# A change to a kernel

A Trainium2 kernel in raw Bass. Each change is traced through the code before it is run; then its result is given, and at the end why.

## The inputs

From the reference program:

~~~python
D_MODEL = 1024
BATCH = 1
SEQ = 256
DEPTH = 1
HEAD_DIM = 64
BRANCH_W = D_MODEL // 4
N_BRANCH = 4
N_HEADS = BRANCH_W // HEAD_DIM
SC_K = 3
SB_BLOCK = 128
SSM_GROUPS = 2
SSM_STATE = 64
SSM_CONV_K = 4
SSM_CHUNK = 256
SSM_CONV_DIM = BRANCH_W + 2 * SSM_GROUPS * SSM_STATE
MOBA_BLOCK = 256
MOBA_TOPK = 3
MOBA_QCHUNK = 128
SEQ_MULTIPLE = 256
FFN_HIDDEN = ((8 * D_MODEL + 3 * 256 - 1) // (3 * 256)) * 256
RMS_EPS = 1e-6
W_A_IN = 3 * BRANCH_W
W_B_IN = 3 * BRANCH_W
W_C_IN = BRANCH_W + SSM_CONV_DIM + N_HEADS
W_D_IN = 3 * BRANCH_W
W_G_IN = N_BRANCH * D_MODEL
IN_SPLITS = [W_A_IN, W_A_IN + W_B_IN, W_A_IN + W_B_IN + W_C_IN,
             W_A_IN + W_B_IN + W_C_IN + W_D_IN]
N_IN = W_A_IN + W_B_IN + W_C_IN + W_D_IN + W_G_IN
DEPTH_2 = 2
N_MIXERS = 2
RET_HEADS = 4
RET_QK_DIM = D_MODEL // RET_HEADS
RET_V_DIM = 2 * RET_QK_DIM
RET_QK_WIDTH = RET_HEADS * RET_QK_DIM
RET_V_WIDTH = RET_HEADS * RET_V_DIM
RET_IN_WIDTH = 2 * RET_QK_WIDTH + 2 * RET_V_WIDTH
def setup_inputs(seed=0):
    out = dict(first_inputs(seed))
    for name, value in second_inputs(seed + 1).items():
        if name != "x":
            out[name + "_2"] = value
    return out
def setup_inputs(seed=0):
    import zlib
    import numpy as np
    out = dict(_drawn_inputs(seed))
    spreads = {}
    factors = {}
    for name, (base, spread) in spreads.items():
        noise = np.random.default_rng([zlib.crc32(name.encode()), seed]).standard_normal(out[name].shape)
        drawn = base * np.exp(spread * noise) if base else spread * noise
        out[name] = __import__('jax').numpy.asarray(drawn.astype(out[name].dtype))
    for name, factor in factors.items():
        out[name] = (out[name] * factor).astype(out[name].dtype)
    return out
~~~

## The kernel

This version passes the check below. Parts that the changes do not touch are left out, as marked.

~~~python
from contextlib import ExitStack
import numpy as np
import concourse.bass as bass
from concourse import mybir
F32 = mybir.dt.float32
F32R = mybir.dt.float32r
BF16 = mybir.dt.bfloat16
I32 = mybir.dt.int32
ACT = mybir.ActivationFunctionType
ALU = mybir.AluOpType
AX = mybir.AxisListType
P = 128
S = 256
TT = S // P
D = 1024
KD = D // P
NH = 4
HD = 64
BW = 256
FF = 2816
NE = 8
FE = 3584
# ... lines 23 to 31 left out
PARAMS = {}
# ... lines 33 to 71 left out
FF_PAIRS = FF // (2 * P)
FF_ROWS = FF // (2 * P)
TILES = FE // (4 * P)
HC = FE // P
# ... lines 76 to 79 left out
RET = FF1 + 2 * FF_PAIRS + FF_ROWS
# ... lines 81 to 99 left out
class Order:
    def __init__(self, engine, sem):
        self.engine, self.sem, self.n = engine, sem, 0
    def done(self, instruction):
        instruction.then_inc(self.sem, 1)
        self.n += 1
        return self.n
    def wait(self, n=None):
        self.engine.wait_ge(self.sem, self.n if n is None else n)
class Kernel:
    def __init__(self, nc, ctx):
        self.nc, self.ctx = nc, ctx
        self.at = 16512
        self.sem = Signals(nc, ctx)
# ... lines 114 to 119 left out
    def place(self, name, shape, dtype=F32, at=None):
        size = int(np.prod(shape[1:])) * mybir.dt.size(dtype)
        if at is None:
            at = self.at
            self.at += -(-size // 32) * 32
        return self.nc.alloc_sbuf_tensor_at(name, shape, dtype, offset=at)
    def region(self, size):
        at = self.at
        self.at += size
        return at
    def allocate(self):
        place = self.place
        self.raw = place("raw", [P, NRAW, SLAB])
# ... lines 133 to 138 stand in the diff
        self.consts = place("consts", [P, NCONST])
        self.stage = place("stage", [P, NSTAGE])
        self.small = place("small", [P, 96])
        self.zero = place("zero", [P, P], BF16)
        self.eps = place("eps", [P, 1])
        self.junk = place("junk", [P, 1])
        self.root = place("root", [P, TT])
        self.ra = ra = self.region(24 * 2 * S * 4)
# ... lines 147 to 152 left out
        self.ps = self.ctx.enter_context(self.nc.psum_tensor("ps", [P, 8, 512], F32))
        self.rstd = self.ps[:, 7, S:2 * S]
        self.x_rows = place("x_rows", [P, TT, D], at=ra)
        self.out_rows = place("out_rows", [P, TT, D], at=ra)
        self.u = place("u", [P, 24, S], at=ra)
        self.y_hi = place("y_hi", [P, KD, S], F32R, at=rb)
        self.y_lo = place("y_lo", [P, KD, S], F32R, at=rb + KD * S * 4)
        self.zb = place("sb_scores", [P, NSTAGE], at=ra + 24576)
        self.sb = place("sb_softplus", [P, NSTAGE], at=ra + 24576 + 6144)
        self.zd = place("moba_scores", [P, NSTAGE], at=ra + 24576 + 12288)
        self.pd = place("moba_turned", [P, NSTAGE], at=ra + 24576 + 18432)
# ... lines 164 to 168 left out
        self.tri = place("ssm_steps", [P, NSTAGE], at=ra + 18 * 1024)
# ... lines 170 to 174 left out
        self.merged = place("merged", [P, KD, S], at=ra + 6144)
        self.m_hi = place("m_hi", [P, KD, S], F32R, at=ra + 24576)
        self.m_lo = place("m_lo", [P, KD, S], F32R, at=ra + 24576 + 8192)
        self.ff_hi = place("ff_hi", [P, FF // P, S], F32R, at=ra)
        self.ff_lo = place("ff_lo", [P, FF // P, S], F32R, at=ra + FF // P * S * 4)
        self.ff_silu = place("ff_silu", [P, 3, 2 * S], at=rb)
        self.ff_act = place("ff_act", [P, 3, 2 * S], at=rb + 6144)
        self.ret_q = place("ret_q", [P, KD, S], at=ra)
        self.ret_k = place("ret_k", [P, KD, S], at=ra + 8192)
        self.ret_v = place("ret_v", [P, TT, 2 * D], at=ra + 16384)
        self.ret_g = place("ret_g", [P, 2 * KD, S], at=ra + 32768)
# ... lines 186 to 188 left out
        self.ret_y_hi = place("ret_y_hi", [P, 2 * KD, S], F32R, at=ra)
        self.ret_y_lo = place("ret_y_lo", [P, 2 * KD, S], F32R, at=rb)
        self.ret_normed = place("ret_normed", [P, TT, 2 * BW], at=rd)
        self.fft = place("fft_features", [P, KD, 2 * S], at=ra)
        self.fft_hi = place("fft_hi", [P, KD, S], F32R, at=rb)
        self.fft_lo = place("fft_lo", [P, KD, S], F32R, at=rb + KD * S * 4)
        self.rows_hi = place("rows_hi", [P, TT, D], F32R, at=rb)
        self.rows_lo = place("rows_lo", [P, TT, D], F32R, at=rb + TT * D * 4)
        at = ra + 32768
        self.routing = {}
        for n in ("logit", "score", "first", "rest", "second", "gate", "chosen"):
            self.routing[n] = place("route_" + n, [P, TT, NE], at=at)
            at += TT * NE * 4
        self.gates = place("gates_of", [P, TT, NE + 1], at=at)
        self.places = place("place_of", [P, TT, NE + 1], at=at + 96)
        self.total = place("chosen_total", [P, NE + 1], at=at + 192)
# ... lines 205 to 220 stand in the diff
        at, _ = PARAMS[name]
        return self.params[:, at + i:at + i + n]
    def const(self, name, n=None):
        at, width = CONSTS[name]
        return self.consts[:, at:at + (n or width)]
    def slots(self, slot0):
        at = CONSTS["slot"][0] + slot0
# ... lines 228 to 234 left out
def flat(a):
    return a[:, :, :].rearrange("p k s -> p (k s)")
# ... lines 237 to 246 left out
def banks(k, first, n=3):
    return k.ps[:, first:first + n, :].rearrange("p b n -> p (b n)")
# ... lines 249 to 252 left out
def expert_slabs(gate_w, up_w, down_w):
# ... lines 254 to 257 left out
    for e in range(NE):
        hidden = lambda w, f: [w[:, e * KD + 4 * half:e * KD + 4 * half + 4, f * 4 * P:(f + 1) * 4 * P] for half in range(2)]
        back = lambda f: [down[:, e * HC + f * 4 + 2 * j:e * HC + f * 4 + 2 * j + 2, :] for j in range(2)]
# ... lines 261 to 291 left out
def sync_loads(k, sync, x, lasting):
    sync.dma_start(k.consts[:, :], lasting).then_inc(k.sem["consts_landed"], 16)
    rows = x.rearrange("a (t p) d -> p (a t) d", p=P)
    for half in range(2):
        c = slice(half * D // 2, (half + 1) * D // 2)
        sync.dma_start(k.x_rows[:, :, c], rows[:, :, c]).then_inc(k.sem[f"x_landed{half}"], 16)
# ... lines 298 to 304 left out
    sem = k.sem
# ... lines 306 to 320 left out
    pe.matmul(out, w_hi, x_hi, start=start, stop=False, **kw)
    pe.matmul(out, w_hi, x_lo, start=False, stop=False, **kw)
    return pe.matmul(out, w_lo, x_hi, start=False, stop=stop, **kw)
def clear_banks(k, pe, which):
    for b in which:
        pe.matmul(k.ps[:, b, :].rearrange("p (a n) -> p a n", n=P), k.zero[:, :],
                  k.zero[:, :].unsqueeze(1).to_broadcast([P, 4, P]), start=True, stop=True)
def tensor_features(k, pe, bank):
    hi, lo = tensor_slab(k, pe)
    hi, lo = (a.rearrange("p (k n) -> p k n", k=KD) for a in (hi, lo))
# ... lines 331 to 335 left out
    mm.then_inc(k.sem["slab_used"], 1)
def tensor_first_features(k, pe, bank, norm):
    hi, lo = tensor_slab(k, pe)
    hi, lo = (a.rearrange("p (k n) -> p k n", k=KD) for a in (hi, lo))
# ... lines 340 to 348 left out
    mm.then_inc(k.sem["slab_used"], 1)
def tensor_norm(k, pe, norm):
    sem, ps = k.sem, k.ps[:, 7, :]
# ... lines 352 to 355 left out
        mm = pe.matmul(ps[:, t:t + 1], k.sq[:, 0, t * P:(t + 1) * P], k.const("ones", 1), start=True, stop=True)
# ... lines 357 to 359 left out
        mm = pe.matmul(ps[:, S + t * P:S + (t + 1) * P], k.spread[:, t, :], k.const("ident"), start=True, stop=True)
    mm.then_inc(sem["rstd_spread"], 1)
def tensor_sum(k, pe, r, i, y_hi, y_lo, last):
    hi, lo = tensor_slab(k, pe)
    hi, lo = (a.rearrange("p (k n) -> p k n", k=2) for a in (hi, lo))
    pairs = [(c, f) for c in range(2) for f in range(KD)] if not last else \
        [(c, 2 * b + f) for b in range(4) for c in range(2) for f in range(2)]
    for c, f in pairs:
        mm = stationary_pair(pe, k.ps[:, SUM_BANK[r] + f // 2, f % 2 * S:(f % 2 + 1) * S],
                             hi[:, c, f * P:(f + 1) * P], lo[:, c, f * P:(f + 1) * P],
                             y_hi[:, 2 * i + c, :], y_lo[:, 2 * i + c, :], False, False, skip_group_check=True)
        if last and c == 1 and f % 2 and f < KD - 1:
            mm.then_inc(k.sem["sum_done"], 1)
    mm.then_inc(k.sem["slab_used"], 1)
def tensor_start(k, pe):
    sem, ps = k.sem, k.ps
# ... lines 376 to 410 left out
        mm = pe.matmul(out[:, P:S], values[:, 1, h * HD:(h + 1) * HD], tail(weights, h), start=False, stop=True)
# ... lines 412 to 420 left out
def tensor_branch(k, pe, place):
    hi, lo = tensor_slab(k, pe)
    hi, lo = (a.rearrange("p (k n) -> p k n", k=2) for a in (hi, lo))
# ... lines 424 to 432 left out
    mm.then_inc(k.sem["slab_used"], 1)
def tensor_mixers(k, pe):
    sem, ps, u, order = k.sem, k.ps, k.u, k.tensor_order
# ... lines 436 to 448 left out
        mm = pe.matmul(tail(banks(k, 0), h), key[:, P:S], q[:, P:S], start=True, stop=True)
# ... lines 450 to 459 left out
        mm = pe.matmul(wide(banks(k, 3), h), q[:, P:S], key, start=True, stop=True)
# ... lines 461 to 467 left out
        mm = pe.matmul(tail(banks(k, 0), h), k.const("suffix"), tail(k.sb, h), start=True, stop=True)
# ... lines 469 to 487 left out
        mm = pe.matmul(wide(banks(k, 0), h)[:, P:S], k.const("ones"), tail(k.tri, h), start=False, stop=True)
# ... lines 489 to 496 left out
        mm = pe.matmul(ps[:, 3 + g, S:W3], b[:, P:S], c[:, P:S], start=True, stop=True)
# ... lines 498 to 507 left out
        mm = pe.matmul(ps[:, 0, c * S:(c + 1) * S], k.const("ones"), u[:, 12 + c, :], start=True, stop=True)
# ... lines 509 to 529 left out
def tensor_feed_forward(k, pe, which):
    sem, norm, r = k.sem, (NORM2, FFN0)[which], (1, 3)[which]
    done = which * FF_PAIRS
# ... lines 533 to 548 left out
def tensor_retention(k, pe):
    sem, ps = k.sem, k.ps
    tensor_norm(k, pe, FINAL1)
    tensor_norm(k, pe, MIX0)
    for h in range(NH):
# ... lines 554 to 560 left out
        for c in range(2):
            if h:
                pe.wait_ge(sem["ret_copied"], 4 * (h - 1) + c + 1)
            hi, lo = tensor_slab(k, pe)
            hi, lo = (a.rearrange("p (k n) -> p k n", k=KD) for a in (hi, lo))
# ... lines 566 to 571 left out
            mm.then_inc(sem["slab_used"], 1)
# ... lines 573 to 614 left out
def tensor_fourier(k, pe):
    sem, ps = k.sem, k.ps
# ... lines 617 to 640 left out
    clear_banks(k, pe, range(4, 8))
# ... lines 642 to 644 left out
def tensor_route(k, pe):
    sem, ps = k.sem, k.ps
# ... lines 647 to 653 left out
    for t in range(TT):
        for half in range(2):
            for c in range(4):
                mm = pe.transpose(ps[:, 2 * t + half, c * P:(c + 1) * P], k.h32[:, 4 * half + c, t * P:(t + 1) * P], k.const("ident"))
            mm.then_inc(sem["rows_turned"], 1)
    chosen = k.routing["chosen"]
    pe.wait_ge(sem["chosen"], 1)
    pe.matmul(ps[:, 6, 0:NE], k.const("before"), chosen[:, 0, :], start=True, stop=True)
    pe.matmul(ps[:, 6, NE:2 * NE], k.const("ones"), chosen[:, 0, :], start=True, stop=False)
# ... lines 663 to 700 stand in the diff
def tensor_give_back(k, pe, e):
    for f in range(KD):
        out = k.ps[:, (2, 3, 6, 7)[f // 2], f % 2 * S:(f % 2 + 1) * S]
        pe.matmul(out, k.ye_hi[:, f * P:(f + 1) * P], k.pick_t[:, :], start=True, stop=False)
# ... lines 705 to 759 stand in the diff
    sem = k.sem
    tensor_norm(k, pe, FINAL2)
    pe.wait_ge(sem["x_scaled"], 2 * KD)
    for t in range(TT):
        for half in range(2):
            for c in range(4):
                mm = pe.transpose(k.ps[:, 2 * t + half, c * P:(c + 1) * P], k.xt[:, 4 * half + c, t * P:(t + 1) * P], k.const("ident"))
# ... lines 767 to 776 left out
def scalar_split(k, act, end=MOE + NE * PER_EXPERT):
    n = k.scalar_slab
    if n >= end:
        return
    act.wait_ge(k.raw_landed[n % NRAW], 16 * (n // NRAW + 1))
    if n >= NSPLIT:
        act.wait_ge(k.sem["slab_used"], n - NSPLIT + 1)
    act.activation(k.hi_slab(n), k.raw_slab(n), ACT.Copy).then_inc(k.sem["split_hi"], 1)
    k.scalar_slab += 1
def scalar_table(k, act, func):
    act.activation(k.junk[:, :], k.eps[:, :], func)
def scalar_square(k, act, b):
    c = slice(2 * b, 2 * b + 2)
    act.activation(k.sq[:, c, :], k.xt[:, c, :], ACT.Square).then_inc(k.sem["squared"], 1)
def scalar_root(k, act, norm):
    act.wait_ge(k.sem["norm_total"], norm + 1)
    act.activation(k.root[:, :], k.ps[:, 7, 0:TT], ACT.Sqrt, scale=1.0 / D, bias=k.eps[:, :]).then_inc(k.sem["root_ready"], 1)
def scalar_norm(k, act, norm):
# ... lines 795 to 797 left out
    for i in range(0, KD, 2):
        act.wait_ge(k.sem["h_whole"], KD * WHOLE[norm] + i + 2)
        act.activation(k.ht_hi[:, i:i + 2, :], k.h32[:, i:i + 2, :], ACT.Copy).then_inc(k.sem["h_hi"], 1)
# ... lines 801 to 807 left out
def scalar_start(k, act):
    sem = k.sem
# ... lines 810 to 817 left out
    for j in range(12):
        scalar_split(k, act)
        if j % 2 == 0:
            act.wait_ge(sem["slab_used"], PROJECT + j + 1)
            act.activation(k.u[:, 2 * j:2 * j + 2, :], pair(k.ps[:, j % NRAW, :]), ACT.Copy).then_inc(sem["u_copied_scalar"], 1)
    order, small = k.scalar_order, k.small
# ... lines 824 to 826 left out
    order.wait()
    last = order.done(act.activation(scratch, scratch, ACT.Exp, scale=-1.0))
    act.activation(rate, k.param("a_log", 0, 8), ACT.Exp)
    order.wait(last)
    act.activation(scratch, scratch, ACT.Ln, bias=1.0).then_inc(sem["steps_log"], 1)
def scalar_gate(k, act, n, raw=True):
    mix = [i for i, what in enumerate(GATES_BRANCHES) if what == "g"]
    act.wait_ge(k.sem["slab_used"], MIX + mix[n] + 1)
    act.activation(k.gate_slots[n], pair(k.ps[:, 6 + n % 2, :]), ACT.Copy if raw else ACT.Sigmoid).then_inc(k.sem["gate_out"], 1)
def scalar_y(k, act, branch, source):
    act.activation(k.y_hi[:, 2 * branch:2 * branch + 2, :], source, ACT.Copy).then_inc(k.sem["y_hi"], 1)
def scalar_mixers(k, act):
    sem, ps, u, order = k.sem, k.ps, k.u, k.scalar_order
    for bank, out in ((6, k.vb), (7, k.vd)):
        act.wait_ge(sem["values_turned"], bank - 5)
        act.activation(out[:, :, :], ps[:, bank, :].rearrange("p (t f) -> p t f", t=TT), ACT.Copy).then_inc(sem["values_copied"], 1)
# ... lines 843 to 846 left out
    order.wait()
    order.done(act.activation(k.sb[:, :], k.sb[:, :], ACT.Exp, scale=-1.0))
    order.wait()
# ... lines 850 to 866 left out
    act.activation(k.xbc_padded[:, :, 3:S + 3], u[:, 14:18, :], ACT.Copy).then_inc(sem["xbc_copied"], 1)
# ... lines 868 to 870 left out
    act.activation(k.pd[:, :], banks(k, 3), ACT.Copy).then_inc(sem["moba_copied"], 1)
# ... lines 872 to 922 left out
    def merged(q):
        act.wait_ge(sem["term_used"], 12 + q + 1)
        act.activation(k.m_hi[:, 2 * q:2 * q + 2, :], k.merged[:, 2 * q:2 * q + 2, :], ACT.Copy).then_inc(sem["merged_hi"], 1)
# ... lines 926 to 932 left out
def scalar_feed_forward(k, act, which):
    sem, norm, r = k.sem, (NORM2, FFN0)[which], (1, 3)[which]
    done, slab = which * FF_PAIRS, (FF1, FF2)[which]
    scalar_norm(k, act, norm)
    scalar_split(k, act)
    for j in range(FF_PAIRS):
# ... lines 939 to 942 left out
        act.wait_ge(sem["slab_used"], slab + 2 * j + 1)
# ... lines 944 to 946 left out
        act.activation(k.ff_hi[:, 2 * j:2 * j + 2, :], pair(k.ff_act[:, b, :]), ACT.Copy).then_inc(sem["ff_hi"], 1)
    scalar_sum(k, act, r, FF_ROWS)
def scalar_retention(k, act):
    sem, ps, order = k.sem, k.ps, k.scalar_order
# ... lines 951 to 956 left out
    for h in range(NH):
        slab = RET + 6 * h
        scalar_split(k, act)
        scalar_split(k, act)
        for c in range(2):
            scalar_split(k, act)
            act.wait_ge(sem["slab_used"], slab + 2 + c + 1)
            act.activation(k.ret_v[:, :, h * 2 * BW + c * BW:h * 2 * BW + (c + 1) * BW],
                           ps[:, 2 + c, :].rearrange("p (t f) -> p t f", t=TT), ACT.Copy).then_inc(sem["ret_copied"], 1)
        for c in range(2):
            scalar_split(k, act)
            act.wait_ge(sem["slab_used"], slab + 4 + c + 1)
# ... lines 969 to 977 left out
    def high(h):
        act.wait_ge(sem["ret_gated"], h + 1)
        act.activation(k.ret_y_hi[:, 4 * h:4 * h + 4, :], k.ret_g[:, 4 * h:4 * h + 4, :], ACT.Copy).then_inc(sem["ret_y_hi"], 1)
# ... lines 981 to 991 left out
def scalar_fourier(k, act):
    sem, ps = k.sem, k.ps
    scalar_norm(k, act, MIX1)
    scalar_split(k, act)
    for b in range(1, KD, 2):
        act.wait_ge(sem["fft_mixed"], b + 1)
        act.activation(k.fft[:, b, :], ps[:, b, :], ACT.Copy).then_inc(sem["fft_copied_scalar"], 1)
    for g in range(4):
        act.wait_ge(sem["fft_done"], g + 1)
        act.activation(k.fft_hi[:, 2 * g:2 * g + 2, :], pair(ps[:, g, :]), ACT.Copy).then_inc(sem["fft_hi"], 1)
    scalar_sum(k, act, 4, KD // 2)
def scalar_route(k, act):
    sem, col = k.sem, k.route_columns
    scalar_norm(k, act, FFN1)
    scalar_split(k, act)
    act.wait_ge(sem["top_two"], 1)
    act.activation(col[:, 8:10], col[:, 6:8], ACT.Exp).then_inc(sem["route_exp"], 1)
# ... lines 1009 to 1024 stand in the diff
            for _ in range(2):
                scalar_split(k, act, end)
            act.wait_ge(sem["slab_used"], used)
            if tile + f:
                act.wait_ge(sem["act_ready"], tile + f)
            act.activation(k.silu[:, :], ps[:, 0, :], ACT.Silu).then_inc(sem["silu"], 1)
# ... lines 1031 to 1050 stand in the diff
            scalar_split(k, act, end)
        act.wait_ge(sem["slab_used"], slab + PER_EXPERT)
# ... lines 1053 to 1059 stand in the diff
    scalar_root(k, act, FINAL2)
    for t in range(TT):
        for half in range(2):
            b = 2 * t + half
            act.wait_ge(sem["out_turned"], b + 1)
            act.activation(k.out_rows[:, t, 4 * P * half:4 * P * (half + 1)], k.ps[:, b, :], ACT.Copy).then_inc(sem["out_copied"], 1)
def scalar_program(k, act):
# ... lines 1067 to 1074 left out
def vector_split(k, dve, end=MOE + NE * PER_EXPERT):
    n = k.vector_slab
    if n >= end:
        return
    dve.wait_ge(k.sem["split_hi"], n + 1)
    dve.tensor_tensor(k.lo_slab(n), k.raw_slab(n), k.hi_slab(n).bitcast(F32), ALU.subtract).then_inc(k.sem["split_lo"], 1)
    k.vector_slab += 1
def vector_add_square(k, dve, norm, b, squared=None):
    sem, order = k.sem, k.vector_order
    dve.wait_ge(sem["squared"], (4 * norm if squared is None else squared) + b + 1)
    if b > 1:
        order.wait()
    order.done(dve.tensor_tensor(k.sq[:, 0:2, :], k.sq[:, 0:2, :], k.sq[:, 2 * b:2 * b + 2, :], ALU.add))
    if b == 3:
        order.wait()
        dve.tensor_tensor(k.sq[:, 0, :], k.sq[:, 0, :], k.sq[:, 1, :], ALU.add).then_inc(sem["squares_summed"], 1)
def vector_root(k, dve, norm):
    sem, order = k.sem, k.vector_order
    dve.wait_ge(sem["root_ready"], norm + 1)
    order.done(dve.reciprocal(k.root[:, :], k.root[:, :]))
    order.wait()
    dve.tensor_scalar(k.spread[:, 0, :], k.const("ones"), k.root[:, 0:1], None, ALU.mult)
    dve.tensor_scalar(k.spread[:, 1, :], k.const("ones"), k.root[:, 1:2], None, ALU.mult).then_inc(sem["root_spread"], 1)
    dve.wait_ge(sem["rstd_spread"], norm + 1)
def vector_norm(k, dve, norm):
    sem = k.sem
    vector_root(k, dve, norm)
    def low(i):
        dve.wait_ge(sem["h_hi"], 4 * PARTS[norm] + i // 2 + 1)
        dve.tensor_tensor(k.ht_lo[:, i:i + 2, :], k.h32[:, i:i + 2, :], k.ht_hi[:, i:i + 2, :].bitcast(F32),
                          ALU.subtract).then_inc(sem["h_lo"], 1)
# ... lines 1106 to 1122 left out
def vector_sum(k, dve, r, steps, norm):
    sem = k.sem
    for i in range(steps - 1):
        vector_split(k, dve)
    for b in range(4):
        if b < 3:
            dve.wait_ge(sem["sum_done"], 3 * r + b + 1)
        else:
            dve.wait_ge(sem["slab_used"], LAST_ROWS[r] + 1)
# ... lines 1132 to 1136 left out
def vector_start(k, dve):
    sem = k.sem
# ... lines 1139 to 1156 left out
    for j in range(12):
        vector_split(k, dve)
        if j % 2:
            dve.wait_ge(sem["slab_used"], PROJECT + j + 1)
            dve.tensor_copy(k.u[:, 2 * j:2 * j + 2, :], pair(k.ps[:, j % NRAW, :])).then_inc(sem["u_copied_vector"], 1)
    order = k.vector_order
    dve.wait_ge(sem["steps_log"], 1)
    dve.scalar_tensor_tensor(ln_gamma, x[:, 8:16], 0.0, scratch[:, 8:16], ALU.min, ALU.subtract).then_inc(sem["rates_ready"], 1)
    order.done(dve.scalar_tensor_tensor(dt, dt, 0.0, scratch[:, 0:8], ALU.max, ALU.add))
    order.wait()
    dve.scalar_tensor_tensor(step, dt, -1.0, rate, ALU.mult, ALU.mult).then_inc(sem["steps_ready"], 1)
def vector_y(k, dve, branch, source, n):
    dve.wait_ge(k.sem["y_hi"], n)
    c = slice(2 * branch, 2 * branch + 2)
    dve.tensor_tensor(k.y_lo[:, c, :], source, k.y_hi[:, c, :].bitcast(F32), ALU.subtract).then_inc(k.sem["y_lo"], 1)
def vector_mixers(k, dve):
    sem, ps, u, order = k.sem, k.ps, k.u, k.vector_order
    zb, sb, zd, ap, cp, dm, xd = k.zb, k.sb, k.zd, k.a_padded, k.xbc_padded, k.dm, k.xd
    small, dt, step, before = k.small, k.small[:, 16:24], k.small[:, 32:40], k.small[:, 48:56]
# ... lines 1176 to 1193 left out
    order.wait(masked)
    dve.tensor_reduce(top[:, 0:4], tail(zd, 0, NH), AX.X, ALU.max)
    order.done(dve.tensor_reduce(top[:, 4:8], wide(zd, 0, NH), AX.X, ALU.max))
    order.wait()
# ... lines 1198 to 1201 left out
    for j in range(3):
        order.wait()
        for c in range(2):
            tap = k.param("a_taps", 3 * c + j)
            if j == 0:
                last = dve.tensor_scalar(u[:, c, :], ap[:, c, 0:S], tap, None, ALU.mult)
            else:
                last = dve.scalar_tensor_tensor(u[:, c, :], ap[:, c, j:j + S], tap, u[:, c, :], ALU.mult, ALU.add)
        order.done(last)
    order.wait()
# ... lines 1212 to 1218 left out
    for h in range(NH):
        dve.tensor_scalar(wide(k.tri, h), prefix_ones, step[:, h:h + 1], None, ALU.mult)
        last = dve.tensor_scalar(tail(k.tri, h), k.const("prefix"), step[:, 4 + h:5 + h], None, ALU.mult)
    last.then_inc(sem["ssm_steps"], 1)
# ... lines 1223 to 1225 left out
    dve.tensor_tensor(zb[:, :], zb[:, :], banks(k, 0), ALU.subtract).then_inc(sem["sb_exponent"], 1)
    dve.wait_ge(sem["moba_exp"], 1)
    order.done(dve.reciprocal(total, total))
    order.wait()
    for t, part in ((0, tail), (1, wide)):
        for h in range(NH):
            last = dve.tensor_scalar(part(zd, h), part(zd, h), total[:, 4 * t + h:4 * t + h + 1], None, ALU.mult)
    last.then_inc(sem["moba_weights"], 1)
    vector_split(k, dve)
    vector_split(k, dve)
    order.wait(zeroed)
    dve.wait_ge(sem["xbc_copied"], 1)
    for j in range(4):
        for c in range(4):
            tap = k.param("ssm_taps", 4 * c + j)
            if j == 0:
                last = dve.tensor_scalar(u[:, 14 + c, :], cp[:, c, 0:S], tap, k.param("ssm_bias", c), ALU.mult, ALU.add)
            else:
                last = dve.scalar_tensor_tensor(u[:, 14 + c, :], cp[:, c, j:j + S], tap, u[:, 14 + c, :], ALU.mult, ALU.add)
        if j < 3:
            order.done(last)
            order.wait()
    last.then_inc(sem["xbc_convolved"], 1)
# ... lines 1249 to 1254 left out
    for h in range(NH):
        dve.scalar_tensor_tensor(wide(dm, h), wide(banks(k, 0), h), before[:, h:h + 1], ssm_wide, ALU.add, ALU.add)
        last = dve.scalar_tensor_tensor(tail(dm, h), wide(banks(k, 0), h)[:, P:S], before[:, 4 + h:5 + h], ssm_tail, ALU.add, ALU.add)
    last.then_inc(sem["ssm_segments"], 1)
    dve.wait_ge(sem["ssm_turned"], 1)
    for t in range(TT):
        for h in range(NH):
            last = dve.tensor_scalar(xd[:, t, h * HD:(h + 1) * HD], ps[:, 5, t * S + h * HD:t * S + (h + 1) * HD],
# ... lines 1263 to 1266 left out
    for g in range(2):
        group = lambda n: ps[:, 3 + g, n].unsqueeze(1).to_broadcast([P, 2, n.stop - n.start])
        dve.tensor_tensor(wide(dm, 2 * g, 2), wide(dm, 2 * g, 2), group(slice(0, S)), ALU.mult)
        last = dve.tensor_tensor(tail(dm, 2 * g, 2), tail(dm, 2 * g, 2), group(slice(S, W3)), ALU.mult)
# ... lines 1271 to 1274 left out
    for c in range(2):
        last = dve.scalar_tensor_tensor(u[:, 14 + c, :], u[:, 14 + c, :], k.param("skip", c), ps[:, c, 0:S], ALU.mult, ALU.add)
# ... lines 1277 to 1283 left out
    order.wait()
    for c in range(2):
        last = dve.scalar_tensor_tensor(u[:, 14 + c, :], u[:, 14 + c, :], k.param("ssm_norm", c), u[:, 16 + c, :], ALU.mult, ALU.mult)
    last.then_inc(sem["ssm_normed"], 1)
# ... lines 1288 to 1290 left out
    def term(n):
        q = n % 4
        chunk = k.merged[:, 2 * q:2 * q + 2, :]
        bank = pair(ps[:, term_bank(n), :])
# ... lines 1295 to 1298 left out
        dve.wait_ge(sem["slab_used"], MIX + GATES_BRANCHES.index(n // 4) + 1)
        if n < 4:
            dve.tensor_tensor(chunk, k.gate_slots[n], bank, ALU.mult).then_inc(sem["term_used"], 1)
            return
        order.done(dve.tensor_tensor(k.gate_slots[n], k.gate_slots[n], bank, ALU.mult))
        order.wait()
        dve.wait_ge(sem["term_used"], n - 3)
        dve.tensor_tensor(chunk, chunk, k.gate_slots[n], ALU.add).then_inc(sem["term_used"], 1)
    for place in range(4):
        if place:
            vector_split(k, dve)
        for q in range(4):
# ... lines 1311 to 1313 left out
            if place == 3:
                c = slice(2 * q, 2 * q + 2)
                dve.wait_ge(sem["merged_hi"], q + 1)
                dve.tensor_tensor(k.m_lo[:, c, :], k.merged[:, c, :], k.m_hi[:, c, :].bitcast(F32),
                                  ALU.subtract).then_inc(sem["merged_lo"], 1)
    vector_sum(k, dve, 0, KD // 2, NORM2)
def vector_feed_forward(k, dve, which):
    sem, norm, r = k.sem, (NORM2, FFN0)[which], (1, 3)[which]
    done, slab = which * FF_PAIRS, (FF1, FF2)[which]
    vector_norm(k, dve, norm)
    vector_split(k, dve)
    for j in range(FF_PAIRS):
# ... lines 1326 to 1328 left out
        dve.wait_ge(sem["slab_used"], slab + 2 * j + 2)
# ... lines 1330 to 1336 left out
        dve.tensor_tensor(k.ff_lo[:, c, :], pair(k.ff_act[:, b, :]), k.ff_hi[:, c, :].bitcast(F32),
                          ALU.subtract).then_inc(sem["ff_lo"], 1)
    vector_sum(k, dve, r, FF_ROWS, (FINAL1, MIX1)[which])
def vector_retention(k, dve):
    sem, ps, order = k.sem, k.ps, k.vector_order
# ... lines 1342 to 1346 left out
    for h in range(NH):
        for b, out in ((0, k.ret_q), (1, k.ret_k)):
            vector_split(k, dve)
            bank = pair(ps[:, b, :])
            dve.wait_ge(sem["slab_used"], RET + 6 * h + b + 1)
# ... lines 1352 to 1354 left out
            dve.tensor_tensor(k.ret_sin[:, :, :], bank, table(1), ALU.mult).then_inc(sem["ret_turned"], 1)
# ... lines 1356 to 1359 left out
        for _ in range(4):
# ... lines 1361 to 1366 left out
    for h in range(NH):
        order.done(dve.tensor_scalar(k.ret_decay[:, h, :, :], distances(1), rate[:, h:h + 1], None, ALU.mult))
        order.wait()
# ... lines 1370 to 1377 left out
    def norm_values(h):
        dve.wait_ge(sem["ret_rotated"], 2 * NH)
        for t in range(TT):
            bank, six, two = ps[:, 4 + t, :], stats[:, 6 * t:6 * t + 6], moments[:, 2 * t:2 * t + 2]
            dve.wait_ge(sem["ret_mixed"], 2 * h + t + 1)
            order.done(dve.bn_stats(six, bank))
            order.wait()
# ... lines 1385 to 1387 left out
            order.wait()
            if h:
                dve.wait_ge(sem["ret_norm_turned"], h)
            dve.tensor_scalar(k.ret_normed[:, t, :], bank, two[:, 0:1], six[:, 0:1], ALU.subtract, ALU.mult).then_inc(sem["ret_normed"], 1)
    def gate(h):
        dve.wait_ge(sem["ret_norm_turned"], h + 1)
        for c in range(4):
            last = dve.scalar_tensor_tensor(k.ret_g[:, 4 * h + c, :], ps[:, 6 + c // 2, c % 2 * S:(c % 2 + 1) * S],
                                            k.param("gn_gain", 4 * h + c), k.ret_g[:, 4 * h + c, :], ALU.mult, ALU.mult)
        last.then_inc(sem["ret_gated"], 1)
        c = slice(4 * h, 4 * h + 4)
        dve.wait_ge(sem["ret_y_hi"], h + 1)
        dve.tensor_tensor(k.ret_y_lo[:, c, :], k.ret_g[:, c, :], k.ret_y_hi[:, c, :].bitcast(F32),
                          ALU.subtract).then_inc(sem["ret_y_lo"], 1)
# ... lines 1402 to 1412 left out
def vector_fourier(k, dve):
    sem, ps = k.sem, k.ps
# ... lines 1415 to 1419 left out
    for g in range(4):
        dve.wait_ge(sem["fft_hi"], g + 1)
        dve.tensor_tensor(k.fft_lo[:, 2 * g:2 * g + 2, :], pair(ps[:, g, :]), k.fft_hi[:, 2 * g:2 * g + 2, :].bitcast(F32),
                          ALU.subtract).then_inc(sem["fft_lo"], 1)
    vector_sum(k, dve, 4, KD // 2, FFN1)
def vector_route(k, dve):
    sem, ps, order, col = k.sem, k.ps, k.vector_order, k.route_columns
    logit, score, first, rest, second, gate, chosen = (k.routing[n] for n in
# ... lines 1428 to 1434 left out
    def pick(values, out, top, mark):
        order.wait()
        order.done(dve.tensor_reduce(top, values[:, :, :], AX.X, ALU.max))
        order.wait()
        order.done(dve.tensor_tensor(score[:, :, :], values[:, :, :], along(top), ALU.is_equal))
        order.wait()
        order.done(dve.tensor_tensor(score[:, :, :], score[:, :, :], preference, ALU.mult))
        order.wait()
        order.done(dve.tensor_reduce(mark, score[:, :, :], AX.X, ALU.max))
        order.wait()
        order.done(dve.tensor_tensor(out[:, :, :], score[:, :, :], along(mark), ALU.is_equal))
    pick(logit, first, col[:, 0:2], col[:, 4:6])
    order.wait()
    order.done(dve.scalar_tensor_tensor(rest[:, :, :], first[:, :, :], NEG, logit[:, :, :], ALU.mult, ALU.add))
    pick(rest, second, col[:, 2:4], col[:, 4:6])
    order.wait()
    dve.tensor_tensor(chosen[:, :, :], first[:, :, :], second[:, :, :], ALU.add).then_inc(sem["chosen"], 1)
    dve.tensor_tensor(col[:, 6:8], col[:, 2:4], col[:, 0:2], ALU.subtract).then_inc(sem["top_two"], 1)
    def low_rows(i):
        t, c = i // 2, slice(i % 2 * 4 * P, (i % 2 + 1) * 4 * P)
        dve.wait_ge(sem["rows_hi"], i + 1)
        return dve.tensor_tensor(k.rows_lo[:, t, c], ps[:, i, :], k.rows_hi[:, t, c].bitcast(F32), ALU.subtract)
    low_rows(0)
    low_rows(1)
    order.done(dve.memset(k.places[:, :, NE:NE + 1], -1.0))
    dve.wait_ge(sem["counted"], 1)
    order.done(dve.scalar_tensor_tensor(k.places[:, :, 0:NE], ps[:, 6, 0:2 * NE].rearrange("p (t e) -> p t e", t=TT),
# ... lines 1462 to 1465 left out
    order.wait(placed)
    order.done(dve.tensor_scalar(k.places[:, :, 0:NE], k.places[:, :, 0:NE], -1.0, None, ALU.add))
    low_rows(3).then_inc(sem["rows_ready"], 1)
def vector_gates(k, dve):
    order, col = k.vector_order, k.route_columns
    first, second, gate = (k.routing[n] for n in ("first", "second", "gate"))
# ... lines 1472 to 1475 left out
    order.wait()
    order.done(dve.reciprocal(col[:, 12:14], col[:, 10:12]))
    order.wait()
    order.done(dve.tensor_tensor(col[:, 14:16], col[:, 8:10], col[:, 12:14], ALU.mult))
    order.wait()
    for t in range(TT):
        last = dve.tensor_scalar(gate[:, t, :], first[:, t, :], col[:, 12 + t:13 + t], None, ALU.mult)
    order.done(last)
    dve.memset(k.gates[:, :, NE:NE + 1], 0.0)
    order.wait()
# ... lines 1486 to 1503 stand in the diff
    dve.wait_ge(sem["silu"], n + 1)
    if n:
        dve.wait_ge(sem["act_turned"], n)
    dve.tensor_tensor(k.act[:, :], k.silu[:, :], k.ps[:, 1, :], ALU.mult).then_inc(sem["act_ready"], 1)
def vector_act_low(k, dve, n, which):
    dve.wait_ge(k.sem["a_hi"], n + 1)
    dve.tensor_tensor(flat(k.a_lo[which]), k.ps[:, 2, :], flat(k.a_hi[which]).bitcast(F32),
                      ALU.subtract).then_inc(k.sem["a_lo"], 1)
def vector_give_back(k, dve, n, final=None):
    sem = k.sem
    for b in range(4):
        c = slice(2 * b, 2 * b + 2)
        dve.wait_ge(sem["given_back"], 4 * n + b + 1)
        dve.tensor_tensor(k.xt[:, c, :], pair(k.ps[:, (2, 3, 6, 7)[b], :]), k.xt[:, c, :], ALU.add).then_inc(sem["given_added"], 1)
        if final is not None and b >= 2:
            vector_add_square(k, dve, FINAL2, b - 1, 4 * FINAL2 + 4 * final)
    if final is not None:
        vector_add_square(k, dve, FINAL2, 3, 4 * FINAL2 + 4 * final)
# ... lines 1522 to 1546 stand in the diff
            vector_act_low(k, dve, tile + f - 1, 0)
# ... lines 1548 to 1553 stand in the diff
            vector_split(k, dve, end)
        vector_act_low(k, dve, tile + TILES - 2, 0)
# ... lines 1556 to 1562 stand in the diff
            vector_split(k, dve, end)
# ... lines 1564 to 1570 stand in the diff
def vector_program(k, dve):
    vector_start(k, dve)
    vector_mixers(k, dve)
    vector_feed_forward(k, dve, 0)
    vector_retention(k, dve)
    vector_feed_forward(k, dve, 1)
    vector_fourier(k, dve)
# ... lines 1578 to 1585 left out
def wait_for_result(k, nc, run):
    for engine in (nc.sync, nc.gpsimd, nc.scalar, nc.vector, nc.tensor):
        engine.wait_ge(k.sem["squares_summed"], FINAL2 + 1 + run)
# ... lines 1589 to 1660 left out
~~~

## The check

Each version is built for the chip and then run in the instruction-level simulator with its race detector on. The run must end, and the outputs must be finite and agree with the reference within bounds. A version can fail by a data race, a semaphore race, a deadlock, NaN or inf, wrong values, a read of memory that it has not written, or a refusal by the build. The simulator fills memory that was never written with NaN and refuses most reads of bytes that still belong to an earlier tile.

## Change 1, to the kernel above

~~~diff
--- before.py
+++ after.py
@@ -133,6 +133,7 @@
         self.w_hi = place("w_hi", [P, NSPLIT, SLAB], F32R)
         self.w_lo = place("w_lo", [P, NSPLIT, SLAB], F32R)
         self.xt = place("xt", [P, KD, S])
+        ht = self.at
         self.ht_hi = place("ht_hi", [P, KD, S], F32R)
         self.ht_lo = place("ht_lo", [P, KD, S], F32R)
         self.params = place("params", [P, NPARAM])
@@ -205,16 +206,19 @@
         self.most = place("most_chosen", [P, 1], I32, at=at + 256)
         self.route_columns = place("route_columns", [P, 16], at=at + 288)
         at = ra
-        self.xg_hi = place("xg_hi", [P, KD, P], F32R, at=at)
-        self.xg_lo = place("xg_lo", [P, KD, P], F32R, at=at + 4096)
-        self.pick = place("pick", [P, TT, P], F32R, at=at + 8192)
-        self.pick_t = place("pick_t", [P, S], F32R, at=at + 9216)
-        self.ye_hi = place("ye_hi", [P, D], F32R, at=at + 10240)
-        self.ye_lo = place("ye_lo", [P, D], F32R, at=at + 14336)
-        self.silu = place("silu", [P, 4 * P], at=at + 18432)
-        self.act = place("act", [P, 4 * P], at=at + 20480)
-        self.a_hi = [place(f"a_hi{i}", [P, 4, P], F32R, at=at + 22528 + 4096 * i) for i in range(2)]
-        self.a_lo = [place(f"a_lo{i}", [P, 4, P], F32R, at=at + 24576 + 4096 * i) for i in range(2)]
+        self.xg_hi = [place(f"xg_hi{i}", [P, KD, 2 * P], F32R, at=(at, ht)[i]) for i in range(2)]
+        self.xg_lo = [place(f"xg_lo{i}", [P, KD, 2 * P], F32R, at=(at, ht)[i] + 8192) for i in range(2)]
+        at = ra + 16384
+        self.pick_t = place("pick_t", [P, S], F32R, at=at)
+        self.ye_hi = place("ye_hi", [P, D], F32R, at=at + 1024)
+        self.ye_lo = place("ye_lo", [P, D], F32R, at=at + 5120)
+        self.silu = place("silu", [P, 4 * P], at=at + 9216)
+        self.act = place("act", [P, 4 * P], at=at + 11264)
+        at = ra + 33792
+        self.a_hi = [place(f"a_hi{i}", [P, 4, P], F32R, at=at + 4096 * i) for i in range(2)]
+        self.a_lo = [place(f"a_lo{i}", [P, 4, P], F32R, at=at + 2048 + 4096 * i) for i in range(2)]
+        self.pick = place("pick", [P, TT, 2 * P], F32R, at=at + 8192)
+        at = ra + 33792 + 10240 - 30720
         self.columns = place("expert_columns", [P, 8], at=at + 30720)
         self.slot_gate = place("slot_gate", [P, 1], at=at + 30752)
     def param(self, name, i=0, n=1):
@@ -663,38 +667,39 @@
     pe.matmul(ps[:, 6, NE:2 * NE], k.const("before"), chosen[:, 1, :], start=False, stop=True)
     pe.matmul(ps[:, 6, 2 * NE:3 * NE], k.const("ones"), chosen[:, 0, :], start=True, stop=False)
     pe.matmul(ps[:, 6, 2 * NE:3 * NE], k.const("ones"), chosen[:, 1, :], start=False, stop=True).then_inc(sem["counted"], 1)
-def tensor_gather(k, pe, e):
-    for f in range(KD):
-        out = k.ps[:, 6 + f // 4, f % 4 * P:(f % 4 + 1) * P]
+def tensor_gather(k, pe, half):
+    for f in range(4 * half, 4 * half + 4):
+        out = k.ps[:, 6 + f % 4 // 2, f % 2 * S:(f % 2 + 1) * S]
         n = 0
         for t in range(TT):
             for part in (k.rows_hi, k.rows_lo):
                 mm = pe.matmul(out, part[:, t, f * P:(f + 1) * P], k.pick[:, t, :], start=n == 0, stop=n == 3)
                 n += 1
     mm.then_inc(k.sem["gathered"], 1)
-def tensor_hidden(k, pe, bank):
+def tensor_hidden(k, pe, bank, e):
+    x_hi, x_lo, own = k.xg_hi[e // 2 % 2], k.xg_lo[e // 2 % 2], slice(e % 2 * P, (e % 2 + 1) * P)
     for half in range(2):
         hi, lo = tensor_slab(k, pe)
         hi, lo = (a.rearrange("p (k n) -> p k n", k=4) for a in (hi, lo))
         for c in range(4):
             i = 4 * half + c
-            pe.matmul(k.ps[:, bank, :], k.xg_hi[:, i, :], hi[:, c, :], start=i == 0, stop=False)
-            pe.matmul(k.ps[:, bank, :], k.xg_hi[:, i, :], lo[:, c, :], start=False, stop=False)
-            mm = pe.matmul(k.ps[:, bank, :], k.xg_lo[:, i, :], hi[:, c, :], start=False, stop=i == KD - 1)
+            pe.matmul(k.ps[:, bank, :], x_hi[:, i, own], hi[:, c, :], start=i == 0, stop=False)
+            pe.matmul(k.ps[:, bank, :], x_hi[:, i, own], lo[:, c, :], start=False, stop=False)
+            mm = pe.matmul(k.ps[:, bank, :], x_lo[:, i, own], hi[:, c, :], start=False, stop=i == KD - 1)
         mm.then_inc(k.sem["slab_used"], 1)
 def tensor_turn_act(k, pe, n):
     pe.wait_ge(k.sem["act_ready"], n + 1)
     for c in range(4):
         mm = pe.transpose(k.ps[:, 2, c * P:(c + 1) * P], k.act[:, c * P:(c + 1) * P], k.const("ident"))
     mm.then_inc(k.sem["act_turned"], 1)
-def tensor_down(k, pe, half, which):
+def tensor_down(k, pe, half, which, first=False):
     a_hi, a_lo = k.a_hi[which], k.a_lo[which]
     hi, lo = tensor_slab(k, pe)
     hi, lo = (a.rearrange("p (k n) -> p k n", k=2) for a in (hi, lo))
     for c in range(2):
         for n in range(2):
             out, w = k.ps[:, 4 + n, :], slice(n * 512, (n + 1) * 512)
-            pe.matmul(out, a_hi[:, 2 * half + c, :], hi[:, c, w], start=False, stop=False, skip_group_check=True)
+            pe.matmul(out, a_hi[:, 2 * half + c, :], hi[:, c, w], start=first and c == 0, stop=False, skip_group_check=True)
             pe.matmul(out, a_hi[:, 2 * half + c, :], lo[:, c, w], start=False, stop=False, skip_group_check=True)
             mm = pe.matmul(out, a_lo[:, 2 * half + c, :], hi[:, c, w], start=False, stop=False, skip_group_check=True)
     mm.then_inc(k.sem["slab_used"], 1)
@@ -705,55 +710,58 @@
         mm = pe.matmul(out, k.ye_lo[:, f * P:(f + 1) * P], k.pick_t[:, :], start=False, stop=True)
         if f % 2:
             mm.then_inc(k.sem["given_back"], 1)
+def tensor_turn_pick(k, pe, e):
+    ps, own = k.ps, slice(e % 2 * P, (e % 2 + 1) * P)
+    pe.wait_ge(k.sem["gates_copied"], e + 1)
+    for t in range(TT):
+        pe.transpose(ps[:, 3, t * P:(t + 1) * P], k.pick[:, t, own].bitcast(F32), k.const("ident"))
+    for t in range(TT):
+        mm = pe.matmul(ps[:, 3, S:S + 1], k.pick[:, t, own].bitcast(F32), k.columns[:, 4 + t:5 + t], start=t == 0, stop=t == TT - 1)
+    mm.then_inc(k.sem["pick_turned"], 1)
 def tensor_experts(k, pe, run):
     sem, ps = k.sem, k.ps
-    pe.wait_ge(sem["pick_built"], run * (NE + 1) + 1)
+    pairs = NE // 2
+    pe.wait_ge(sem["pick_built"], run * pairs + 1)
     pe.wait_ge(sem["rows_ready"], 1)
-    tensor_gather(k, pe, 0)
-    pe.wait_ge(sem["xg_lo"], run * (NE + 1) + 1)
-    pe.wait_ge(sem["y_cleared"], run + 1)
+    for half in range(2):
+        if run or half:
+            pe.wait_ge(sem["xg_lo"], 2 * run * pairs + half)
+        tensor_gather(k, pe, half)
+    pe.wait_ge(sem["xg_lo"], 2 * run * pairs + 2)
     for e in range(run * NE, run * NE + NE):
-        tile, back = e * TILES, (e + run) * 4
+        tile = e * TILES
         first = e == run * NE
         if not first:
             pe.wait_ge(sem["silu"], tile)
-        tensor_hidden(k, pe, 0)
+        tensor_hidden(k, pe, 0, e)
         if not first:
             pe.wait_ge(sem["ye_lo"], e)
-        tensor_give_back(k, pe, e)
-        tensor_hidden(k, pe, 1)
-        pe.wait_ge(sem["gates_copied"], e + 1)
-        pe.wait_ge(sem["given_added"], back + 2)
-        for t in range(TT):
-            pe.transpose(ps[:, 3, t * P:(t + 1) * P], k.pick[:, t, :].bitcast(F32), k.const("ident"))
-        for t in range(TT):
-            mm = pe.matmul(ps[:, 3, S:S + 1], k.pick[:, t, :].bitcast(F32), k.columns[:, 4 + t:5 + t], start=t == 0, stop=t == TT - 1)
-        mm.then_inc(sem["pick_turned"], 1)
-        pe.wait_ge(sem["given_added"], back + 1)
-        clear_banks(k, pe, (4, 5))
-        for f in range(1, TILES - 1):
+            tensor_give_back(k, pe, e)
+        tensor_hidden(k, pe, 1, e)
+        for f in range(1, TILES):
             pe.wait_ge(sem["silu"], tile + f)
-            tensor_hidden(k, pe, 0)
+            tensor_hidden(k, pe, 0, e)
+            if not first:
+                pe.wait_ge(sem["given_added"], 4 * e)
             tensor_turn_act(k, pe, tile + f - 1)
-            tensor_hidden(k, pe, 1)
+            if f == 2:
+                tensor_turn_pick(k, pe, e)
+            if f in (4, 5) and e % 2 and e < run * NE + NE - 1:
+                pe.wait_ge(sem["pick_built"], e // 2 + 2)
+                if f == 5:
+                    pe.wait_ge(sem["xg_lo"], e + 2)
+                tensor_gather(k, pe, f - 4)
+            tensor_hidden(k, pe, 1, e)
             pe.wait_ge(sem["a_lo"], tile + f)
-            for half in range(2):
-                tensor_down(k, pe, half, 0)
-        pe.wait_ge(sem["silu"], tile + TILES - 1)
-        tensor_hidden(k, pe, 0)
-        tensor_turn_act(k, pe, tile + TILES - 2)
-        pe.wait_ge(sem["pick_built"], e + run + 2)
-        pe.wait_ge(sem["given_added"], back + 4)
-        tensor_gather(k, pe, e + 1)
-        tensor_hidden(k, pe, 1)
-        pe.wait_ge(sem["a_lo"], tile + TILES - 1)
-        tensor_down(k, pe, 0, 0)
-        tensor_turn_act(k, pe, tile + TILES - 1)
-        tensor_down(k, pe, 1, 0)
+            tensor_down(k, pe, 0, 0, f == 1)
+            if f == TILES - 1:
+                tensor_turn_act(k, pe, tile + f)
+            tensor_down(k, pe, 1, 0)
         pe.wait_ge(sem["a_lo"], tile + TILES)
         for half in range(2):
             tensor_down(k, pe, half, 1)
-        pe.wait_ge(sem["xg_lo"], e + run + 2)
+        if e % 2 and e < run * NE + NE - 1:
+            pe.wait_ge(sem["xg_lo"], e + 3)
     pe.wait_ge(sem["ye_lo"], run * NE + NE)
     tensor_give_back(k, pe, NE)
 def tensor_finish(k, pe):
@@ -1009,16 +1017,21 @@
     for i in range(4):
         act.wait_ge(sem["rows_turned"], i + 1)
         act.activation(k.rows_hi[:, i // 2, i % 2 * 4 * P:(i % 2 + 1) * 4 * P], k.ps[:, i, :], ACT.Copy).then_inc(sem["rows_hi"], 1)
+def gathered(k, n):
+    c = slice(n % 2 * 4, n % 2 * 4 + 4)
+    return k.xg_hi[n // 2 % 2][:, c, :], k.xg_lo[n // 2 % 2][:, c, :], banks(k, 6, 2).rearrange("p (f s) -> p f s", f=4)
 def scalar_gathered(k, act, n):
-    act.wait_ge(k.sem["gathered"], n)
-    act.activation(flat(k.xg_hi), k.ps[:, 6:8, :].rearrange("p b n -> p (b n)"), ACT.Copy).then_inc(k.sem["xg_hi"], 1)
+    hi, _, bank = gathered(k, n)
+    act.wait_ge(k.sem["gathered"], n + 1)
+    act.activation(hi, bank, ACT.Copy).then_inc(k.sem["xg_hi"], 1)
 def scalar_act(k, act, n, which):
     act.wait_ge(k.sem["act_turned"], n + 1)
     act.activation(flat(k.a_hi[which]), k.ps[:, 2, :], ACT.Copy).then_inc(k.sem["a_hi"], 1)
 def scalar_experts(k, act, run):
     sem, ps = k.sem, k.ps
     end = MOE + (run + 1) * NE * PER_EXPERT
-    scalar_gathered(k, act, run * (NE + 1) + 1)
+    for half in range(2):
+        scalar_gathered(k, act, run * NE + half)
     for e in range(run * NE, run * NE + NE):
         tile, slab = e * TILES, MOE + e * PER_EXPERT
         def silu(f, used):
@@ -1031,20 +1044,20 @@
         silu(0, slab + 2)
         for _ in range(2):
             scalar_split(k, act, end)
-        act.wait_ge(sem["pick_turned"], e + 1)
-        act.activation(k.pick_t[:, :], ps[:, 3, 0:S], ACT.Copy)
-        act.activation(k.slot_gate[:, :], ps[:, 3, S:S + 1], ACT.Copy).then_inc(sem["slot_gated"], 1)
-        for f in range(1, TILES - 1):
+        for f in range(1, TILES):
             silu(f, slab + 6 * f)
             scalar_act(k, act, tile + f - 1, 0)
-            for _ in range(4):
+            for _ in range(2):
                 scalar_split(k, act, end)
-        silu(TILES - 1, slab + 6 * TILES - 6)
-        scalar_act(k, act, tile + TILES - 2, 0)
-        for _ in range(2):
-            scalar_split(k, act, end)
-        act.wait_ge(sem["slab_used"], slab + 6 * TILES - 4)
-        scalar_gathered(k, act, e + run + 2)
+            if f == 2:
+                act.wait_ge(sem["pick_turned"], e + 1)
+                act.activation(k.pick_t[:, :], ps[:, 3, 0:S], ACT.Copy)
+                act.activation(k.slot_gate[:, :], ps[:, 3, S:S + 1], ACT.Copy).then_inc(sem["slot_gated"], 1)
+            if f in (4, 5) and e % 2 and e < run * NE + NE - 1:
+                scalar_gathered(k, act, e + f - 3)
+            if f < TILES - 1:
+                for _ in range(2):
+                    scalar_split(k, act, end)
         scalar_split(k, act, end)
         scalar_act(k, act, tile + TILES - 1, 1)
         for _ in range(3):
@@ -1053,7 +1066,7 @@
         act.wait_ge(sem["slot_gated"], e + 1)
         act.activation(k.ye_hi[:, :], ps[:, 4:6, :].rearrange("p b n -> p (b n)"), ACT.Copy, scale=k.slot_gate[:, :]).then_inc(sem["ye_hi"], 1)
     for b in range(4):
-        act.wait_ge(sem["given_added"], (run + 1) * 4 * (NE + 1) - 4 + b + 1)
+        act.wait_ge(sem["given_added"], (run + 1) * 4 * NE - 4 + b + 1)
         scalar_square(k, act, b)
 def scalar_finish(k, act):
     sem = k.sem
@@ -1486,18 +1499,18 @@
     for t in range(TT):
         last = dve.scalar_tensor_tensor(k.gates[:, t, 0:NE], second[:, t, :], col[:, 14 + t:15 + t], gate[:, t, :], ALU.mult, ALU.add)
     order.done(last)
-def vector_pick(k, dve, e, slots):
+def vector_pick(k, dve, pair_of, slots):
     order = k.vector_order
     order.wait()
-    order.done(dve.tensor_copy(k.columns[:, 0:TT], k.places[:, :, e:e + 1].rearrange("p t e -> p (t e)")))
-    order.wait()
-    for t in range(TT):
-        last = dve.tensor_scalar(k.pick[:, t, :], slots, k.columns[:, t:t + 1], None, ALU.is_equal)
+    for e in range(2):
+        for t in range(TT):
+            last = dve.tensor_scalar(k.pick[:, t, e * P:(e + 1) * P], slots,
+                                     k.places[:, t, 2 * pair_of + e:2 * pair_of + e + 1], None, ALU.is_equal)
     last.then_inc(k.sem["pick_built"], 1)
 def vector_gathered(k, dve, n):
-    dve.wait_ge(k.sem["xg_hi"], n)
-    dve.tensor_tensor(flat(k.xg_lo), k.ps[:, 6:8, :].rearrange("p b n -> p (b n)"), flat(k.xg_hi).bitcast(F32),
-                      ALU.subtract).then_inc(k.sem["xg_lo"], 1)
+    hi, lo, bank = gathered(k, n)
+    dve.wait_ge(k.sem["xg_hi"], n + 1)
+    dve.tensor_tensor(lo, bank, hi.bitcast(F32), ALU.subtract).then_inc(k.sem["xg_lo"], 1)
 def vector_act(k, dve, n, used):
     sem = k.sem
     dve.wait_ge(sem["slab_used"], used)
@@ -1522,25 +1535,24 @@
 def vector_experts(k, dve, run):
     sem, order = k.sem, k.vector_order
     end, slots = MOE + (run + 1) * NE * PER_EXPERT, k.slots(run * P)
-    dve.memset(k.ye_hi[:, :].bitcast(F32), 0.0)
-    dve.memset(k.ye_lo[:, :].bitcast(F32), 0.0)
-    dve.memset(k.pick_t[:, :].bitcast(F32), 0.0).then_inc(sem["y_cleared"], 1)
     vector_pick(k, dve, 0, slots)
     if run == 0:
         vector_gates(k, dve)
-    vector_gathered(k, dve, run * (NE + 1) + 1)
+    for half in range(2):
+        vector_gathered(k, dve, run * NE + half)
     for e in range(run * NE, run * NE + NE):
         tile, slab, i = e * TILES, MOE + e * PER_EXPERT, e - run * NE
         for _ in range(2):
             vector_split(k, dve, end)
-        vector_give_back(k, dve, e + run)
+        if i:
+            vector_give_back(k, dve, e - 1)
         for _ in range(2):
             vector_split(k, dve, end)
+        vector_act(k, dve, tile, slab + 4)
         order.wait()
+        if e:
+            dve.wait_ge(sem["pick_turned"], e)
         dve.tensor_copy(k.columns[:, 4:4 + TT], k.gates[:, :, i:i + 1].rearrange("p t e -> p (t e)")).then_inc(sem["gates_copied"], 1)
-        vector_act(k, dve, tile, slab + 4)
-        dve.wait_ge(sem["pick_turned"], e + 1)
-        vector_pick(k, dve, i + 1, slots)
         for f in range(1, TILES - 1):
             for _ in range(2):
                 vector_split(k, dve, end)
@@ -1548,6 +1560,11 @@
             for _ in range(2):
                 vector_split(k, dve, end)
             vector_act(k, dve, tile + f, slab + 6 * f + 2)
+            if f == 3 and i % 2 and i < NE - 1:
+                dve.wait_ge(sem["pick_turned"], e + 1)
+                vector_pick(k, dve, i // 2 + 1, slots)
+            if f in (4, 5) and i % 2 and i < NE - 1:
+                vector_gathered(k, dve, e + f - 3)
             for _ in range(2):
                 vector_split(k, dve, end)
         for _ in range(2):
@@ -1556,7 +1573,6 @@
         for _ in range(2):
             vector_split(k, dve, end)
         vector_act(k, dve, tile + TILES - 1, slab + 6 * TILES - 4)
-        vector_gathered(k, dve, e + run + 2)
         vector_split(k, dve, end)
         vector_act_low(k, dve, tile + TILES - 1, 1)
         for _ in range(3):
@@ -1564,7 +1580,7 @@
         dve.wait_ge(sem["ye_hi"], e + 1)
         dve.scalar_tensor_tensor(k.ye_lo[:, :], k.ps[:, 4:6, :].rearrange("p b n -> p (b n)"), k.slot_gate[:, :],
                                  k.ye_hi[:, :].bitcast(F32), ALU.mult, ALU.subtract).then_inc(sem["ye_lo"], 1)
-    vector_give_back(k, dve, (run + 1) * (NE + 1) - 1, run)
+    vector_give_back(k, dve, (run + 1) * NE - 1, run)
 def vector_finish(k, dve):
     k.vector_order = Order(dve, k.sem["vector_finish_order"])
     vector_norm_in_place(k, dve, FINAL2)
~~~

### Trace

1. Hunks in order.
- Allocation: saves `ht`, the address of `ht_hi`/`ht_lo`.
- Layout: `xg_hi`/`xg_lo` become two buffers 256 slots wide (at `ra` and at `ht`). `pick` doubles, and `pick_t`, `ye_*`, `silu`, `act`, `a_*` and the columns move.
- PE: gather in halves of four features into banks 6 and 7; `tensor_hidden` slices by expert; `tensor_down` gains `first`; new `tensor_turn_pick`; new expert schedule without the clear or the dummy give-back.
- ScalarE: `gathered` helper, half gathers, later `pick_t` copy, new `given_added` target.
- VectorE: picks per pair, no memsets, `gates_copied` moved, picks at f=3, gathers at f=4 and 5.

2. Bytes from `ra`, a region of 49152. `xg_hi[0]` is 0..8192 and `xg_lo[0]` 8192..16384. `pick_t` reaches 17408, `ye_hi` 21504, `ye_lo` 25600, `silu` 27648, `act` 29696. The routing tensors start at 32768; seven of 64 bytes reach 33216, and `route_columns` ends at 33568. `a_hi[0]` starts at 33792, the four a buffers end at 41984, and `pick` ends at 44032. The columns sit at 44032 and `slot_gate` at 44064. No two meet. `xg_*[1]` needs 8192+8192 at `ht`, exactly `ht_hi` and `ht_lo`.

3. Is `ht` still live? It is written for pair 1 at e=1, f=4, by ScalarE after `gathered`. The matmuls that read it are earlier on PE, where matmuls complete in order. The final norm is called in place. Where `sq` and `h32` live is left out. The printed h32 transposes precede `rows_ready`.

4. Shapes. For f=4..7 the gather bank is `6 + f % 4 // 2` = 6,6,7,7, with columns 0 or 256. Flattened, that is (f%4)*256, which matches `"p (f s) -> p f s", f=4`. The moving operand is 256 wide, and each output fits a bank. Two groups share a bank, but the first ends before the second starts, so the second's cleared bits cost nothing. `x_hi[:, i, own]` is [128,128]. `places[:, t, j:j+1]` is [P,1] fp32, a legal pointer scalar; its last writer is closed by `order.wait()`.

5. Gather counts. Initial halves are n=0,1: `gathered` 1,2 and `xg_lo` 1,2. PE waits 1 before half 1 and 2 before hidden. At e=1: f=4 gives n=2, f=5 gives n=3. PE waits `xg_lo` e+2=3 before the second half and e+3=4 at expert end. At e=5 they are n=6,7, with waits 7 and 8. Run 1 starts at n=8 with wait 8, then 9 and 10; e=9 waits 11 and 12. Buffer n//2%2 agrees with e//2%2.

6. Picks. `pick_built`: initially 1, then at i=1,3,5 it reaches 2,3,4. PE waits e//2+2 = 2,3,4. In run 1 the start waits 5 and e=9 waits 6. Can the pick be overwritten early? `vector_pick` at f=3 waits `pick_turned` e+1, raised at f=2 after PE's last read of that pair. Both experts of a pair have been turned by then.

7. Give-back counts. The first expert has none. At e=1 VectorE takes n=0, waits 1..4, and raises `given_added` to 4; PE waits 4*e=4. At e=7 the value is 28; the final n=7 reaches 32. ScalarE waits 32-4+b+1 = 29..32. Run 1: e=9 uses n=8 and PE waits 36, which agrees. With the dummy gone, the memsets of `ye_*` and `pick_t` have no reader left.

8. Banks.
- Bank 2: at f=1 PE waits `given_added` before `tensor_turn_act`; before the give-back it had waited `a_lo` tile+TILES.
- Bank 3: `turn_pick` at f=2 follows the same wait, and the next give-back waits `ye_lo`, which follows `slot_gated`.
- Banks 6, 7: gather at f=4 follows `given_added`; the next give-back follows `xg_lo` e+3.
- For e=0, banks 0 to 3 are released by `rows_ready`.
- Run 1's first writes follow `pick_built` 5, issued behind VectorE's final additions and an `order.wait()`.

9. Banks 4 and 5 lose `clear_banks`. Does every column start afresh? `tensor_down(k, pe, 0, 0, f == 1)` sets start on c==0 for n=0 and n=1, each a full 512-column bank, on the hi*hi product only. Later products have start=False and accumulate. The previous readers are closed by `ye_lo` e. No stop is set, but the group check is skipped and the Trainium skill's page on PSUM says `last_mm` has no effect. The earlier use of these banks is partly in left-out lines.

10. `tensor_turn_pick` reads columns 4 and 5. VectorE writes them after waiting `pick_turned` e, then raises `gates_copied` e+1, which PE awaits. Overwriting `slot_gate` at f=2 is safe against `ye_lo` of e-1, because PE passed `ye_lo` e before turning. `pick_t` was read by an earlier PE give-back.

11. Split totals. ScalarE: 2+2+6*4+5*2+1+3=42. VectorE: 4+5*6+2+2+1+3=42. PE: f=1 uses slabs 4..9 and f=6 uses 34..39, then 40 and 41. `slab + 6 * f` still names the end of hidden 0.

12. Deadlock at e=1, f=4. PE waits `pick_built` 2. VectorE issues it after `vector_act(tile+3)`, which needs slab_used 20. ScalarE passes silu(4), act(3) and two splits, then takes gather n=2. VectorE runs `vector_act(tile+4)`, needing slab_used 26 from the hidden 1 behind the gather; PE does not wait on `xg_lo` there. At f=5 PE does hidden 0 and turn_act, then waits `xg_lo` 3. VectorE has passed act(tile+4) and ScalarE needs nothing later. ScalarE's silu(5) and act(4) precede gather n=3 and need only work ahead of PE's wait. After gather(1), hidden 1 gives slab_used 32, which frees `vector_act(tile+5)`, then `vector_gathered`, then more splits. At f=2 ScalarE waits for the turned pick, which needs `gates_copied`, issued after `vector_act(tile)`. No cycle appears. NSPLIT is left out, but the new gather points sit within the former split counts.

13. a buffers: at f=6 `tensor_turn_act` runs between the two downs, and from its bank ScalarE fills `a_hi[1]`, while down 1 reads buffer 0. ScalarE's rewrite of buffer 0 waits for a turn that PE issues after the old downs.

14. Weighing. No fault was found. The riskiest new accesses are the gather into banks 6 and 7 in mid-expert, closed by `pe.wait_ge(sem["given_added"], 4 * e)` and the `xg_lo` waits, and the start flag that replaces the clear, closed by `ye_lo`. Remaining doubt lies in the unseen layout and the unstopped group. The forecast is a pass.

Verdict before the run: it passes the check (chance of passing: 85 in 100).

### Result

The version passed the check. It also gave the right result on a Trainium2 chip.

## Why change 1 passed

A near version read memory that it had not written, or went out of bounds:

~~~text
RuntimeError: Attempt to read data for sbuf tensor place_of_114 (id: 71) accessed memory that's potentially conflicting with
  - a_hi0_127 (line 125, 
~~~

From that version to this one:

~~~diff
--- before.py
+++ after.py
@@ -215,9 +215,9 @@
         self.silu = place("silu", [P, 4 * P], at=at + 9216)
         self.act = place("act", [P, 4 * P], at=at + 11264)
-        at = ra + 33280
+        at = ra + 33792
         self.a_hi = [place(f"a_hi{i}", [P, 4, P], F32R, at=at + 4096 * i) for i in range(2)]
         self.a_lo = [place(f"a_lo{i}", [P, 4, P], F32R, at=at + 2048 + 4096 * i) for i in range(2)]
         self.pick = place("pick", [P, TT, 2 * P], F32R, at=at + 8192)
-        at = ra + 33280 + 10240 - 30720
+        at = ra + 33792 + 10240 - 30720
         self.columns = place("expert_columns", [P, 8], at=at + 30720)
         self.slot_gate = place("slot_gate", [P, 1], at=at + 30752)
~~~

The tightest place is the moved block of activation buffers. The routing block starts at `ra` + 32768. Seven 64-byte tiles reach 33216. `gates_of` then occupies 33216 to 33288 and `place_of` 33312 to 33384, and `route_columns` ends at 33568.

The line `at = ra + 33792` starts `a_hi[0]` 224 bytes beyond that end. `pick` ends at 44032, where the columns begin, inside the 49152-byte region.

The near version had 33280, so `a_hi[0]` covered 33280 to 35328. That takes in all of `place_of` and the last 8 bytes of `gates_of`. The message names `place_of` and `a_hi0`, and only this base and the dependent columns base differ. The reading instruction is not named. It is likely `vector_pick` at the first odd expert, f=3, which reads `k.places` after ScalarE has filled `a_hi[0]`.

The deciding rule is the checker's, from the message: most reads under the old name of bytes last written through another tensor are refused, this one included. The layout is the code's. On a chip the near version would likely compare slots with activation values; not run. The kernel before the change ended its activation buffers at 30720, below the routing block.

The trace in hindsight. Step 2 decided it: it places the routing tiles up to 33216, `route_columns` to 33568 and `a_hi[0]` at 33792, and all three recount correctly. It does not list `gates_of` and `place_of`, which lie between. The gather, give-back, pick and 42-slab counts of steps 5, 6, 7 and 11 also recount. Step 3 (liveness of `ht`), step 9 (earlier use of banks 4 and 5) and the NSPLIT remark in step 12 rest on left-out lines. The pass shows no fault there in the simulator, and the chip run gave right values.

To carry over. When buffers move beside small tables that are still read inside the loop, add up the end of every table in bytes and compare it with the new base, including tables the diff does not edit.
